# A change to a kernel

A Trainium2 kernel in raw Bass. Each change is traced through the code before it is run; then its result is given, and at the end why.

## The inputs

From the reference program:

~~~python
D_MODEL = 1024
BATCH = 1
SEQ = 256
DEPTH = 2
GRID_W = 64
CTX_LEN = 256
D_MIX = D_MODEL
EPS = 1e-6
LB_FLOOR = 1e-30
NEG_BIG = -1e4
A_HEADS = 4
A_HD = 64
A_WIDTH = A_HEADS * A_HD
CHUNK = 64
B_GROUPS = 4
B_WIDTH = D_MIX // 4
B_GW = B_WIDTH // B_GROUPS
POOL_WINDOWS = (2, 4, 8, 16)
C_HEADS = 8
C_KV_HEADS = 2
C_HD = 64
C_WIDTH = C_HEADS * C_HD
C_KV_WIDTH = C_KV_HEADS * C_HD
Q_BLOCK = 128
ROPE_THETA = 10000.0
N_EXPERTS = 16
N_GROUPS = 4
E_PER_GROUP = N_EXPERTS // N_GROUPS
TOP_K = 2
D_EXPERT = D_MODEL // 2
IN_SIZES = (A_WIDTH, A_WIDTH, A_WIDTH, A_WIDTH, A_WIDTH, B_WIDTH, C_WIDTH, C_KV_WIDTH, C_KV_WIDTH)
IN_COLS = 5 * A_WIDTH + B_WIDTH + C_WIDTH + 2 * C_KV_WIDTH
kernel_name = "hybrid_hgrn2_pool_gqa_grouped_moe_dit"
_drawn_inputs = setup_inputs
def setup_inputs(seed: int = 0) -> dict:
    key = jax.random.key(seed)
    ks = jax.random.split(key, 21)
    def nrm(k, shape, s):
        return jax.random.normal(k, shape, jnp.float32) * s
    return {
        "x": nrm(ks[0], (BATCH, SEQ, D_MODEL), 1.0),
        "c": nrm(ks[1], (BATCH, D_MODEL), 1.0),
        "ctx": nrm(ks[2], (BATCH, CTX_LEN, D_MODEL), 1.0),
        "c_ctx": nrm(ks[3], (D_MODEL,), 1.0),
        "w_mod": nrm(ks[4], (DEPTH, D_MODEL, 6 * D_MODEL), 0.5 * D_MODEL ** -0.5),
        "b_mod": nrm(ks[5], (DEPTH, 6 * D_MODEL), 0.02),
        "norm1_g": 1.0 + nrm(ks[6], (DEPTH, D_MODEL), 0.05),
        "norm2_g": 1.0 + nrm(ks[7], (DEPTH, D_MODEL), 0.05),
        "w_in": nrm(ks[8], (DEPTH, D_MODEL, IN_COLS), D_MODEL ** -0.5),
        "w_out": nrm(ks[9], (DEPTH, D_MIX, D_MODEL), D_MIX ** -0.5),
        "hgrn_lb": nrm(ks[10], (DEPTH, 2, A_WIDTH), 1.0),
        "hgrn_norm_g": 1.0 + nrm(ks[11], (DEPTH, A_HD), 0.05),
        "pool_w": nrm(ks[12], (DEPTH, B_GROUPS, B_GW, B_GW), B_GW ** -0.5),
        "pool_scale": 1.0 + nrm(ks[13], (DEPTH, B_WIDTH), 0.05),
        "q_norm_g": 1.0 + nrm(ks[14], (DEPTH, C_HD), 0.05),
        "k_norm_g": 1.0 + nrm(ks[15], (DEPTH, C_HD), 0.05),
        "router_w": nrm(ks[16], (D_MODEL, N_EXPERTS), D_MODEL ** -0.5),
        "router_b": nrm(ks[17], (N_EXPERTS,), 0.01),
        "moe_w_gate": nrm(ks[18], (DEPTH, N_EXPERTS, D_MODEL, D_EXPERT), D_MODEL ** -0.5),
        "moe_w_up": nrm(ks[19], (DEPTH, N_EXPERTS, D_MODEL, D_EXPERT), D_MODEL ** -0.5),
        "moe_w_down": nrm(ks[20], (DEPTH, N_EXPERTS, D_EXPERT, D_MODEL), D_EXPERT ** -0.5),
    }
def setup_inputs(seed=0):
    import zlib
    import numpy as np
    out = dict(_drawn_inputs(seed))
    spreads = {}
    factors = {'q_norm_g': 3.849,
     'k_norm_g': 8.0,
     'hgrn_lb': 3.827,
     'hgrn_norm_g': 3.914,
     'pool_scale': 3.199}
    for name, (base, spread) in spreads.items():
        noise = np.random.default_rng([zlib.crc32(name.encode()), seed]).standard_normal(out[name].shape)
        drawn = base * np.exp(spread * noise) if base else spread * noise
        out[name] = __import__('jax').numpy.asarray(drawn.astype(out[name].dtype))
    for name, factor in factors.items():
        out[name] = (out[name] * factor).astype(out[name].dtype)
    return out
~~~

## The kernel

This version passes the check below. Parts that the changes do not touch are left out, as marked.

~~~python
def build(nc, T, debug=None):
    import concourse.bass as bass
    from concourse import mybir
    from concourse.alu_op_type import AluOpType as ALU
    from contextlib import ExitStack
    f32, i32, u32, u8 = mybir.dt.float32, mybir.dt.int32, mybir.dt.uint32, mybir.dt.uint8
    ACT, AX = mybir.ActivationFunctionType, mybir.AxisListType.X
    P = 128
    D = T["x"].shape[-1]
    SEQ, CTX = T["x"].shape[1], T["ctx"].shape[1]
    L = T["w_mod"].shape[0]
    KD = D // P
    HD = 64
    TT = SEQ + CTX
    NT = TT // P
# ... lines 16 to 22 left out
    LEVELS = [1, 2, 4, 8, 16, 32, 64]
    SLAB = KD * 512
    NMOD, NIN, NWO = 6 * D // 512, 5, D // 512
    NSL = NMOD + NIN + NWO
    QK = 640
    NEG = -1e30
    ctx = ExitStack()
    with ctx:
# ... lines 31 to 34 left out
        x_sb = sb("x_sb", [P, NT, D])
        mod = sb("mod", [P, 6, D])
        ring = sb("ring", [P, 2, SLAB])
        actT = sb("actT", [P, KD, TT])
        rows = sb("rows", [P, NT, D])
        arena = sb("arena", [P, 22528])
        ident = sb("ident", [P, P])
        before = sb("before", [P, P])
        ones = sb("ones", [P, P])
        headsep = sb("headsep", [P, P])
        masks = sb("masks", [P, len(LEVELS), P], u8)
        rope = sb("rope", [P, SEQ // P, 2, HD])
        invcnt = sb("invcnt", [P, 2, SEQ])
        gain_qk = sb("gain_qk", [P, 2, HD])
        cmix = sb("cmix", [P, KD, P])
        gain_o = sb("gain_o", [P, HD])
# ... lines 51 to 55 left out
        idx = sb("idx", [P, 2, NT], u32)
        offs = sb("offs", [P, NE + 4], i32)
        ps = [ctx.enter_context(nc.psum_tensor(f"bank{i}", [P, 512], f32)) for i in range(8)]
        X_s = nc.dram_tensor("expert_in", [2 * TT + CAP, D], f32).ap()
        Y_s = nc.dram_tensor("expert_out", [2 * TT + CAP, D], f32).ap()
        def cut(tensor, start):
            at = [start]
            def take(n):
                at[0] += n
                return tensor[:, at[0] - n:at[0]]
            return take
        take = cut(arena, 0)
        q_t = take(1024).rearrange("p (c t) -> p c t", c=2)
        f_t = [take(1024), take(1024)]
        v_a = take(1024).rearrange("p (j c) -> p j c", j=NT)
        g_a = take(1024).rearrange("p (j c) -> p j c", j=NT)
        qkv = take(3072).rearrange("p (j c) -> p j c", j=NT)
        dpool = take(1024).rearrange("p (c t) -> p c t", c=2)
# ... lines 74 to 95 stand in the diff
        junk = take(2 * D).rearrange("p (a n) -> p a n", a=2)
        ZW = 272
# ... lines 98 to 104 stand in the diff
        xe = take(2 * D).rearrange("p (b n) -> p b n", b=2)
        xeT = take(KD * P).rearrange("p (k s) -> p k s", k=KD)
        sgl = take(FE)
        act_e = take(FE)
        aT = take(KF * P).rearrange("p (k s) -> p k s", k=KF)
        y_e = take(D)
        wtmp, junk2 = sgl, y_e
        yg = arena[:, 0:4 * 2 * D].rearrange("p (i c n) -> p i c n", i=4, c=2)
        take = cut(small, 0)
        cond = take(2 * KD).rearrange("p (a k) -> p a k", a=2)
        ss = take(NT)
        rstd = take(NT)
        mhalf = take(64)
        ssq = take(NT * 10).rearrange("p (j h) -> p j h", j=NT)
        rsq = take(NT * 10).rearrange("p (j h) -> p j h", j=NT)
# ... lines 120 to 132 left out
        def proj_groups(l):
            lat = range(tiles_of(l))
            return ([("cq", j) for j in lat] + [("ck", j) for j in range(NT)]
                    + [("q", 0), ("q", 1), ("f", (0, 0)), ("f", (0, 1)), ("f", (1, 0)), ("f", (1, 1))] + [("v", j) for j in range(NT)]
                    + [("b", 0), ("b", 1)] + [("g", j) for j in lat])
        def tiles_of(l):
            return NT if l == 0 else SEQ // P
        PROJ = [proj_groups(l) for l in range(L)]
# ... lines 141 to 143 left out
        m_ = lambda l, a: [("m", l, s) for s in a]
        w_ = lambda k, l, a: [(k, l, s) for s in a]
        IN_ORDER = (3, 4, 0, 1, 2)
        RING = (m_(0, range(5)) + w_("i", 0, IN_ORDER) + m_(0, range(5, 11)) + w_("o", 0, range(NWO)) + m_(0, [11]) + m_(1, [0, 1, 2])
                + m_(1, range(3, 8)) + w_("i", 1, IN_ORDER) + m_(1, [8, 9]) + w_("o", 1, range(NWO)) + m_(1, [10, 11]))
        RING_LOOP = [RING.index(("m", 1, 3)), len(RING)]
        AMONG = [{5: 5, 11: 6, 17: 7, 24: 8}, {8: 8}]
        AFTER_ATTN = [9, 9]
        IN_STATES = [[10], []]
        ROUTER_MODS = [[(1, 0), (1, 1), (1, 2)], [(1, 10), (1, 11)]]
        def wanted_half(l, z, w, a):
            if l == 0:
                return z.rearrange("p (n a w) -> p n a w", a=2, w=w)[:, :, a, :]
            return z.rearrange("p (c t) -> p c t", c=2)[:, :, 0:SEQ].rearrange("p c (n a w) -> p c n a w", a=2, w=w)[:, :, :, a, :]
        def wanted_q(l, z, tot, w, a, b):
            if l == 0:
                nb = 1024 // (2 * w)
                return wanted_half(l, z, w, a), tot.rearrange("p (n a) -> p n a", a=2)[:, :, b:b + 1].broadcast_to([P, nb, w])
# ... lines 162 to 167 stand in the diff
            return 6 + s % 2 if (l, s) in [(0, a) for a in range(5)] + [(1, a) for a in range(3, 8)] else 7
        def mod_free(l, s):
            m = NMOD * l + s
            return m - 1 if mod_bank(l, s) != mod_bank(*divmod(m - 1, NMOD)) else m
# ... lines 172 to 181 stand in the diff
        ml = [sem(f"s_expert_slab{i}") for i in range(6)]
        class Eng:
            def __init__(self, eng):
                self.e, self.n = eng, {}
            def up(self, name, k=1):
                self.n[name] = self.n.get(name, 0) + k
                return self.n[name]
            def wait(self, name, value):
                self.e.wait_ge(S[name], value)
            def next(self, name, k=1):
                self.e.wait_ge(S[name], self.up(name, k))
            def lag(self, name, value):
                if value > 0:
                    self.e.wait_ge(S[name], value)
            def step(self, ins, name):
                ins.then_inc(S[name], 1)
                self.e.wait_ge(S[name], self.up(name))
# ... lines 199 to 201 left out
        def long_lists(eng, l):
            n_max = eng.value_load(offs[0:1, NE + 2:NE + 3], min_val=0, max_val=TT)
            return eng.If(n_max > LONG_FROM)
        @block.sync
        def _(sp):
            E = Eng(sp)
            n = [0]
            def slabs(upto):
                while n[0] < upto:
                    kind, l, c = RING[n[0]]
                    width = 256 if (kind, c) == ("i", 4) else 512
                    cols = slice(512 * c, 512 * c + width)
# ... lines 214 to 217 left out
                    E.lag("slab_used", n[0] - 1)
# ... lines 219 to 225 left out
            for l in range(L):
# ... lines 227 to 252 left out
                with sp.Fori(0, NE // 2 - 1) as i:
                    for u in range(2):
# ... lines 255 to 257 left out
                        sp.wait_ge(S["xtr2"], i * 2 + ((NE + 1) * l + u + 1))
                        expert_rows(i * 2 + (2 + u), u)
                E.wait("xtr2", (NE + 1) * l + NE - 1)
# ... lines 261 to 278 left out
            for i in range(SEQ // P):
                E.wait("comb_p" if i % 2 else "comb", NT // 2 + 1)
# ... lines 281 to 283 left out
        def _(pool):
# ... lines 285 to 290 left out
            E.step(g.memset(mhalf, -0.5), "pstep")
# ... lines 292 to 294 left out
            for l in range(L):
                nt2 = NT if l == 0 else SEQ // P
                E.next("rstd_d")
                powr(rstd[:, 0:NT], ss[:, 0:NT], None, "rstd_p")
                M = 8
                E.wait("ht", PH[l])
                for z in Z:
                    E.step(g.memset(z[:, :, :, :], 0.0), "zbuf")
                E.next("kq_d")
                powr(rsq, ssq, None, "qk_p")
                E.next("bpool", 2)
                n_ = ZW - 1
                E.step(g.tensor_tensor(Z[1][:, :, :, 0:n_], Z[0][:, :, :, 0:n_], Z[0][:, :, :, 1:n_ + 1], ALU.add), "pstep")
                x0 = lambda p0, c: Z[0][p0:p0 + 64, c, :, M:M + SEQ]
                dv = lambda p0, c: dpool[p0:p0 + 64, c, :].rearrange("p (s t) -> p s t", s=2)
                ic = lambda p0, c: invcnt[p0:p0 + 64, c, :].unsqueeze(1).broadcast_to([64, 2, SEQ])
                def finish(zsum, p0, c, half):
                    E.step(g.tensor_tensor(dv(p0, c), zsum[p0:p0 + 64, c, :, M - half:M - half + SEQ], ic(p0, c), ALU.mult), "pstep")
                    E.step(g.tensor_tensor(dv(p0, c), dv(p0, c), x0(p0, c), ALU.subtract), "dp")
                finish(Z[1], 0, 0, 1)
                n_ -= 2
                E.step(g.tensor_tensor(Z[2][:, :, :, 0:n_], Z[1][:, :, :, 0:n_], Z[1][:, :, :, 2:n_ + 2], ALU.add), "pstep")
                finish(Z[2], 64, 0, 2)
                n_ -= 4
                E.step(g.tensor_tensor(Z[1][:, 1, :, 0:n_], Z[2][:, 1, :, 0:n_], Z[2][:, 1, :, 4:n_ + 4], ALU.add), "pstep")
                finish(Z[1], 0, 1, 4)
# ... lines 321 to 339 stand in the diff
                    E.next("ogn")
                    powr(rsq[:, j, 0:4], ssq[:, j, 0:4], None, "rd_p")
                E.next("rstd_d")
                powr(rstd[:, 0:nt2], ss[:, 0:nt2], None, "rstd_p")
                E.next("slots_d")
                if l == 0:
                    E.wait("ginit", 16)
                tiles = range(NT) if l == 0 else range(SEQ // P)
                for i in tiles:
                    for c in range(2):
                        g.indirect_dma_start(out=X_s, out_offset=bass.IndirectOffsetOnAxis(ap=idx[:, c, i:i + 1], axis=0),
                                             in_=rows[:, i, :], in_offset=None).then_inc(S["scat"], 16)
                E.wait("ystore", 16 * (NE * (l + 1) + 1))
                with long_lists(pool, l):
                    pool.wait_ge(LONG[l]["store"], 16 * NE * tiles_of(l))
                for i in tiles:
                    for c in range(2):
                        g.indirect_dma_start(out=yg[:, i, c, :], out_offset=None, in_=Y_s[0:2 * TT, :],
                                             in_offset=bass.IndirectOffsetOnAxis(ap=idx[:, c, i:i + 1], axis=0)
                                             ).then_inc(gats[i], 16)
                for i in tiles:
                    if i % 2:
                        E.n["comb_v"] = E.n.get("comb_v", 0) + 1
                        E.wait("comb_v", E.n["comb_v"])
                        E.step(g.tensor_tensor(yg[:, i, 0, :], yg[:, i, 0, :], mod[:, 5, :], ALU.mult), "pstep")
                        xt = x_sb[:, (i if l == 0 else 2 * i), :]
                        g.tensor_tensor(xt, xt, yg[:, i, 0, :], ALU.add).then_inc(S["comb_p"], 1)
        @block.tensor
        def _(pe):
            E = Eng(pe)
            mm, tr = nc.tensor.matmul, nc.tensor.transpose
# ... lines 371 to 377 left out
            def rows_transposed(i):
                for kk in range(2):
                    g_ = E.n.get("ht", 0)
                    E.lag("ht_ev", g_ - 1)
                    for k in range(4):
                        last = tr(ps[2 + g_ % 2][:, k * P:(k + 1) * P], rows[:, i, 4 * kk + k::KD], ident[:])
# ... lines 384 to 393 left out
            for l in range(L):
# ... lines 395 to 412 left out
                def qk_turned(j):
# ... lines 414 to 418 left out
                    tr(ps[2 + g_ % 2][:, 0:P], qkr[:, j % 2, 4 * P:5 * P], ident[:]).then_inc(S["qkt"], 1)
                    E.up("qkt")
                E.wait("mod_ev", NMOD * l + (5 if l == 0 else 8))
                gi = 0
                for s in IN_ORDER:
# ... lines 424 to 428 left out
                    for c, j in jobs:
# ... lines 430 to 437 left out
                        if (c, j) == jobs[-1]:
                            pe.wait_ge(S["proj"], E.n["proj"])
                            pe.sem_inc(S["slab_used"], 1)
# ... lines 441 to 443 left out
                E.wait("qkt_ev", E.n["qkt"])
                E.wait("proj_d", E.n["proj"])
                units = [(j, h) for j in range(nt2) for h in range(8)]
                def scores(u):
                    j, h = units[u]
                    a = 64 * (h // 4)
                    g_ = E.n.get("sc", 0)
                    E.lag("sexp", g_ - 2)
                    keys = slice(0, TT) if j < SEQ // P else slice(SEQ, TT)
                    nk = keys.stop - keys.start
                    mm(ps[g_ % 3][:, 0:nk], qT[a:a + 64, h % 4, j * P:(j + 1) * P], kT[a:a + 64, keys],
                       start=True, stop=True).then_inc(S["sc"], 1)
                    E.up("sc")
                def values(u):
                    j, h = units[u]
                    kt = range(NT) if j < SEQ // P else range(SEQ // P, NT)
                    E.next("pnorm")
                    g_ = E.n.get("ptr", 0)
                    E.lag("pt_ev", g_ - 1)
                    for m, _ in enumerate(kt):
                        last = tr(ps[3 + g_ % 2][:, m * P:(m + 1) * P], Pb[:, g_ % 4, m * P:(m + 1) * P], ident[:])
                    last.then_inc(S["ptr"], 1)
                    E.up("ptr")
                    return g_, kt
                def outv(u, g_, kt):
                    j, h = units[u]
                    E.next("pt_ev")
                    E.lag("pv_ev", g_ - 1)
                    for m, t_ in enumerate(kt):
                        last = mm(ps[5 + g_ % 2][0:64, 0:P], qkv[:, t_, QK + 64 * (h // 4):QK + 64 * (h // 4) + 64],
                                  PT[:, g_ % 2, m * P:(m + 1) * P], start=(m == 0), stop=(m == len(kt) - 1))
                    last.then_inc(S["pv"], 1)
                    E.up("pv")
# ... lines 477 to 485 left out
                        mod_slab(l, AMONG[l][u])
                    if u < len(units):
                        turned[u] = values(u)
                E.wait("pv_ev", E.n["pv"])
                E.wait("mod_ev", NMOD * l + max(AMONG[l].values()) + 1)
                E.next("dp", 4)
# ... lines 492 to 539 stand in the diff
                            o, hc = ps[j][:, (2 * c + a) * HD:(2 * c + a + 1) * HD], slice(a * HD, (a + 1) * HD)
                            for d in range(2):
                                mm(o, QF[d][:, c * 512 + j * P:c * 512 + (j + 1) * P], S_st[:, d, c, j, hc], start=(d == 0), stop=False)
                            last = mm(o, A_s[:, j, 2 * c + a, :], v_a[:, j, (2 * c + a) * HD:(2 * c + a + 1) * HD], start=False, stop=True)
                    last.then_inc(S["omm"], 1)
                for j in range(nt2):
                    E.next("o_fin")
                    for c in range(2):
                        last = tr(ps[4 + j][:, c * P:(c + 1) * P], osb[:, j, c * P:(c + 1) * P], ident[:])
                    last.then_inc(S["otr"], 1)
                E.next("omix", nt2)
                for s in range(NWO):
                    w = slab_in(("o", l, s))
                    for i in range(nt2):
                        g_ = E.n.get("wo", 0)
                        E.lag("wo_ev", g_ - 3)
                        for k in range(KD):
                            last = mm(ps[g_ % 4][:], actT[:, k, i * P:(i + 1) * P], w[:, k, :], start=(k == 0), stop=(k == KD - 1))
                        last.then_inc(S["wo"], 1)
                        E.up("wo")
                    pe.wait_ge(S["wo"], E.n["wo"])
                    pe.sem_inc(S["slab_used"], 1)
                if l == 0:
                    mod_slab(l, 11)
                E.wait("wo_ev", E.n["wo"])
                def logits(i):
                    E.wait("ht_ev", E.n["ht"] - 2 * (nt2 - 1 - i) if i == nt2 - 1 else E.n["ht"] - 2)
                    for k in range(KD):
                        last = mm(ps[4][:, i * NE:(i + 1) * NE], actT[:, k, i * P:(i + 1) * P], rw[:, k, :],
# ... lines 569 to 579 left out
                for i in range(nt2 + 1):
                    for j in range(min(i + 1, nt2)):
                        lhs = before if j == i else ones
                        last = mm(ps[5][:, i * NE:(i + 1) * NE], lhs[:], oh[:, j, :], start=(j == 0), stop=(j == min(i, nt2 - 1)))
# ... lines 584 to 590 left out
                def x_transposed(u, h):
                    for k in range(4 * h, 4 * h + 4):
                        last = tr(ps[X0 + h][:, (k % 4) * P:(k % 4 + 1) * P], xe[:, u, k::KD], ident[:])
                    last.then_inc(S["xtr2" if h else "xtr"], 1)
# ... lines 595 to 597 left out
                with pe.Fori(0, NE // 2) as i:
                    for u in range(2):
# ... lines 600 to 624 left out
                        pe.wait_ge(S["y_a"], i * 2 + (b17 + u + 1))
# ... lines 626 to 631 left out
                E.wait("y_a", b17 + NE + 1)
# ... lines 633 to 661 left out
                if l == 0:
                    E.wait("mod_ev", NMOD + 3)
# ... lines 664 to 666 left out
        def _(act):
            E = Eng(act)
            A = nc.scalar.activation
            def copy(o, i):
                return A(o, i, ACT.Copy)
            def bias(l, a, b):
                act.dma_start(mod[:, a:b, :].rearrange("p a n -> p (a n)"),
                              T["b_mod"][l:l + 1, a * D:b * D].broadcast_to([P, (b - a) * D])).then_inc(S["modb"], 16)
            def norm_gain(l, name, halves=(0, 1)):
                for h in halves:
                    act.dma_start(gn_half[h], T[name][l:l + 1, 512 * h:512 * h + 512].broadcast_to([P, 512])).then_inc(S["gnb"], 16)
            def gains(l):
                act.dma_start(gain_qk[:, 0, :], T["q_norm_g"][l:l + 1, :].broadcast_to([P, HD])).then_inc(S["gains"], 16)
                act.dma_start(gain_qk[:, 1, :], T["k_norm_g"][l:l + 1, :].broadcast_to([P, HD])).then_inc(S["gains"], 16)
                act.dma_start(gain_o[:], T["hgrn_norm_g"][l:l + 1, :].broadcast_to([P, HD])).then_inc(S["gains"], 16)
# ... lines 682 to 690 left out
            act.dma_start(gn[:, 0, :], T["norm1_g"][0:1, :].broadcast_to([P, D])).then_inc(S["modb"], 16)
            act.dma_start(ident[:], T["k_ident"]).then_inc(S["consts"], 16)
            act.dma_start(before[:], T["k_before"]).then_inc(S["consts"], 16)
            act.dma_start(headsep[:], T["k_headsep"]).then_inc(S["consts"], 16)
# ... lines 695 to 698 left out
            act.dma_start(rb[:], T["router_b"].rearrange("(a e) -> a e", a=1).broadcast_to([P, NE])).then_inc(S["consts"], 16)
# ... lines 700 to 704 left out
            act.dma_start(X_s[2 * TT:2 * TT + CAP, :].rearrange("(a p) d -> p a d", p=P),
                          actT[:].rearrange("p k t -> p (k t)")[:, 0:4 * D].rearrange("p (a d) -> p a d", a=4)).then_inc(S["ginit"], 16)
# ... lines 707 to 711 left out
            E.wait("ginit", 16)
            E.wait("ystore", 16)
            for l in range(L):
                nt2 = NT if l == 0 else SEQ // P
                E.wait("x_in", 32)
                def squares(tiles, ts, jb):
                    for i in range(tiles):
                        if l:
                            E.wait("comb_p" if i % 2 else "comb", i // 2 + 1)
# ... lines 721 to 741 left out
                def qk_out(j):
                    g_ = E.n.get("qkt", 0)
                    E.next("qkt")
                    if j < nt2:
                        E.step(copy(qT[:, :, j * P:(j + 1) * P], ps[g_ % 2][:].rearrange("p (c t) -> p c t", c=4)), "astep")
                    E.step(copy(kT[:, j * P:(j + 1) * P], ps[2 + g_ % 2][:, 0:P]), "qkt_ev")
                for gi, (kind, a) in enumerate(PROJ[l]):
                    g_ = E.n.get("proj", 0)
                    b = ps[4 + g_ % 4]
                    E.next("proj")
                    if kind == "q":
                        E.step(A(q_t[:, a, 0:nt2 * P], b[:, 0:nt2 * P], ACT.Sigmoid), "sgm")
                    elif kind == "f":
                        d, c = a
                        E.step(A(f_t[d][:, c * 512:(c + 1) * 512], b[:], ACT.Sigmoid), "astep")
                        E.step(A(KG[d][:, c * 512:(c + 1) * 512], b[:], ACT.Sigmoid, scale=-1.0), "sgm")
                    elif kind == "g":
                        E.step(A(g_a[:, a, :], b[:, 0:256], ACT.Sigmoid), "sgm")
                    elif kind == "v":
                        E.step(copy(v_a[:, a, :], b[:, 0:256]), "proj_x")
                    elif kind == "b":
                        E.lag("zbuf", 3 * (l + 1))
                        ns = nt2 * P // SEQ
                        E.step(copy(Z[0][:, a, 0:ns, 8:8 + SEQ], b[:, 0:nt2 * P].rearrange("p (s t) -> p s t", s=ns)), "bpool")
                    elif kind == "cq":
                        E.step(copy(qkv[:, a, 0:512], b[:]), "proj_x")
                    elif kind == "ck":
                        E.step(copy(qkv[:, a, 512:768], b[:, 0:256]), "proj_x")
# ... lines 770 to 774 left out
                for u in range(len(units) + 2):
                    if u < len(units):
                        j, h = units[u]
                        nk = TT if j < SEQ // P else CTX
                        g_ = E.n.get("sexp", 0)
                        E.next("scmax")
                        E.lag("ptr", g_ - 3)
                        E.step(A(Pb[:, g_ % 4, 0:nk], ps[g_ % 3][:, 0:nk], ACT.Exp, bias=nmx[:, u:u + 1], scale=HD ** -0.5,
                                 accum_out=rsum[:, u:u + 1]), "sexp")
                    if u >= 2:
                        j, h = units[u - 2]
                        nk = TT if j < SEQ // P else CTX
                        g_ = E.n.get("pt_ev", 0)
                        E.next("ptr")
# ... lines 789 to 814 stand in the diff
                for j in range(nt2):
                    E.next("otr")
                    dst = actT[:, 0:2, :]
                    if l == 0:
                        s_, i0 = j // 2, 2 * (j % 2)
                        dst = dst.rearrange("p c (i s t) -> p c i s t", i=4, s=2)[:, :, i0:i0 + 2, s_, :]
                        src = ps[4 + j][:, 0:256].rearrange("p (c i t) -> p c i t", c=2, i=2)
# ... lines 822 to 824 left out
                    E.step(copy(dst, src), "omix")
                for i in range(nt2):
                    E.next("xdone")
# ... lines 828 to 834 left out
                GB, UB, AB, X0, X1, D0, D1 = 0, 1, 2, 3, 4, 5, 6
                b17, b16 = (NE + 1) * l, NE * l
                E.wait("scat", 16 * 2 * (NT if l == 0 else NT + SEQ // P))
                if l == 0:
                    bias(1, 2, 5)
                    E.wait("gnb", 48)
                    norm_gain(1, "norm1_g", (1,))
# ... lines 842 to 851 stand in the diff
                        A(sgl, ps[GB][:], ACT.Silu).then_inc(S["silu"], 1)
                        act.wait_ge(S["xtr2"], i * 2 + (b17 + u + 2))
                        copy(xeT[:, 4:8, :], ps[X1][:].rearrange("p (k s) -> p k s", k=4)).then_inc(S["xe_a"], 1)
                        act.wait_ge(S["moe_used"], i * 6 + (3 * b16 + 3 * u + 3))
                        act.wait_ge(S["ystore"], i * 32 + 16 * (b16 + u + 1))
                        copy(y_e[:, 0:512], ps[D0][:]).then_inc(S["y_a"], 1)
                        act.wait_ge(S["y_a"], i * 2 + (b17 + u + 2))
                        act.wait_ge(S["y_d"], i * 2 + (b17 + u + 2))
                        at = act.value_load(offs[0:1, bass.ds(i * 2 + u, 1)], min_val=0, max_val=2 * TT)
                        act.dma_start(Y_s[bass.ds(at, P), :], y_e).then_inc(S["ystore"], 16)
                with long_lists(act, l):
                    O, nj = LONG[l], tiles_of(l)
# ... lines 864 to 867 left out
                for i in range(nt2):
                    act.wait_ge(gats[i], 32 * (l + 1))
                    A(yg[:, i, 0, :], yg[:, i, 0, :], ACT.Copy, scale=wts[:, 0, i:i + 1]).then_inc(S["comb_a"], 1)
        @block.vector
        def _(dve):
# ... lines 873 to 876 left out
            def tt(o, a, b, op, name="vstep"):
                E.step(v.tensor_tensor(o, a, b, op), name)
            def conditioning(a, c, name="vstep"):
                E.step(v.tensor_copy(cmix[:, :, 64 * a:64 * a + 64], cond[:, c, :].unsqueeze(2).broadcast_to([P, KD, 64])), name)
            def mod_out(l, s):
                seg, half = s // 2, s % 2
                biases = {(0, 0): 2, (0, 4): 3, (1, 0): 4, (1, 4): 5, (1, 10): 6}
                if (l, s) in biases:
                    E.wait("modb", 16 * biases[l, s])
                if (l, s) in ((1, 2), (1, 3)):
                    E.wait("gnb", 16 * (s + 1))
                if s == 8:
                    E.wait("gnb", 32 + 64 * l)
                E.wait("slab_used", used(("m", l, s)))
                dst = mod[:, seg, 512 * half:512 * half + 512]
                tt(dst, ps[mod_bank(l, s)][:], dst, ALU.add, "mod_ev")
                if seg in (1, 4):
                    gain = gn[:, 0, 512 * half:512 * half + 512] if (l, seg) == (0, 1) else gn_half[half]
                    st(v.scalar_tensor_tensor(out=dst, in0=dst, scalar=1.0, in1=gain, op0=ALU.add, op1=ALU.mult))
                if (l, s) == (1, 3):
                    conditioning(1, 0, "condm")
# ... lines 898 to 915 left out
            for l in range(L):
# ... lines 917 to 935 left out
                def qk_made(j):
# ... lines 937 to 941 left out
                    if j >= 2:
                        E.wait("qkt", NT * l + j - 1)
# ... lines 944 to 960 left out
                for gi, (kind, a) in enumerate(PROJ[l]):
# ... lines 962 to 975 left out
                        E.step(v.tensor_scalar(ks, ks, o_, None, ALU.mult), "proj_d")
# ... lines 977 to 981 left out
                    elif kind == "b":
                        E.next("bpool")
                        dve.sem_inc(S["proj_d"], 1)
                        E.up("proj_d")
                    else:
                        E.next("proj_x")
                        dve.sem_inc(S["proj_d"], 1)
                        E.up("proj_d")
                    if (kind, a) == ("ck", NT - 1):
# ... lines 991 to 1001 left out
                for u in range(len(units) + 3):
                    if u < len(units):
                        j, h = units[u]
                        nk = TT if j < SEQ // P else CTX
                        g_ = E.n.get("sc", 0)
                        E.next("sc")
                        st(v.reduce_max(mx[:, u:u + 1], ps[g_ % 3][:, 0:nk], AX))
                        E.step(v.tensor_scalar(nmx[:, u:u + 1], mx[:, u:u + 1], -HD ** -0.5, None, ALU.mult), "scmax")
                    if 1 <= u <= len(units):
                        j, h = units[u - 1]
                        nk = TT if j < SEQ // P else CTX
                        g_ = E.n.get("sexp", 0)
# ... lines 1014 to 1016 left out
                    if u - 1 in AMONG[l]:
                        mod_out(l, AMONG[l][u - 1])
                    if u >= 3:
                        j, h = units[u - 3]
                        g_ = E.n.get("pv", 0)
# ... lines 1022 to 1024 left out
                            src = src.rearrange("p (i t) -> p i t", i=2)
                        E.step(v.tensor_copy(mixcols(4 + h // 2, 64 * (h % 2), j), src), "pv_ev")
                for c in range(2):
                    E.next("ymm")
                    if l == 0:
                        dst = actT[:, 2 + c, :].rearrange("p (i s t) -> p s i t", i=4, s=2)
                        src = ps[7][:].rearrange("p (s i t) -> p s i t", s=2, i=4)
# ... lines 1032 to 1075 stand in the diff
                            j, jn = ORDER[d][s], ORDER[d][s + 1]
                            tot = tots[d][:, toff - nb + 4 * c + j:toff - nb + 4 * c + j + 1]
                            E.step(v.scalar_tensor_tensor(out=S_st[:, d, c, jn, :], in0=S_st[:, d, c, j, :], scalar=tot,
                                                          in1=U_m[:, s, (2 * d + c) * P:(2 * d + c + 1) * P],
                                                          op0=ALU.mult, op1=ALU.add), "vstep")
                dve.sem_inc(S["stv"], 1)
                for s in IN_STATES[l]:
                    mod_out(l, s)
                for j in range(nt2):
                    E.next("o_ev")
                    tt(osq[:, j, :], osb[:, j, :], osb[:, j, :], ALU.mult)
                    st(v.tensor_reduce(ssq[:, j, 0:4], osq[:, j, :].rearrange("p (h d) -> p h d", d=HD), AX, ALU.add))
                    E.step(v.tensor_scalar(ssq[:, j, 0:4], ssq[:, j, 0:4], 1.0 / HD, EPS, ALU.mult, ALU.add), "ogn")
                for j in range(nt2):
                    E.next("rd_p")
                    o3 = osb[:, j, :].rearrange("p (h d) -> p h d", d=HD)
                    tt(o3, o3, rsq[:, j, 0:4].unsqueeze(2).broadcast_to([P, 4, HD]), ALU.mult)
                    tt(osb[:, j, :], osb[:, j, :], g_a[:, j, :], ALU.mult, "o_fin")
# ... lines 1094 to 1096 left out
                for s in range(NWO):
                    for i in range(nt2):
                        g_ = E.n.get("wo", 0)
                        E.next("wo")
                        cs = slice(512 * s, 512 * s + 512)
                        tt(wtmp, ps[g_ % 4][:], mod[:, 2, cs], ALU.mult, "wo_ev")
                        xt = x_sb[:, (i if l == 0 else 2 * i), cs]
                        tt(xt, xt, wtmp, ALU.add, "xdone" if s == NWO - 1 else "vstep")
                norm_rows(nt2, [i if l == 0 else 2 * i for i in range(nt2)], 3)
                if l == 0:
                    mod_out(l, 11)
                R = cut(rtmp, 0)
                n16, n4 = nt2 * NE, nt2 * NG
                scs = R(64)[:, 0:n16]
                sel, t1, t2, oh1, oh2, msl = (R(64)[:, 0:n16] for _ in range(6))
# ... lines 1112 to 1115 left out
                bc = lambda a, g_, n: a.unsqueeze(2).broadcast_to([P, g_, n])
                E.next("sig")
                tt(r3(sel, NE), r3(scs, NE), rb[:].unsqueeze(1).broadcast_to([P, nt2, NE]), ALU.add)
# ... lines 1119 to 1171 left out
                dve.sem_inc(S["y_d"], 1)
# ... lines 1173 to 1212 left out
def shape_constants(seq, ne, cap):
    import numpy as np
    p = np.arange(128)
    ident = np.eye(128, dtype=np.float32)
    before = (p[:, None] < p[None, :]).astype(np.float32)
    headsep = ((p[:, None] // 64) == (p[None, :] // 64)).astype(np.float32)
    masks = np.stack([((p[:, None] // w) ^ (p[None, :] // w)) == 1 for w in (1, 2, 4, 8, 16, 32, 64)], 1).astype(np.float32)
# ... lines 1220 to 1253 left out
~~~

## The check

Each version is built for the chip and then run in the instruction-level simulator with its race detector on. The run must end, and the outputs must be finite and agree with the reference within bounds. A version can fail by a data race, a semaphore race, a deadlock, NaN or inf, wrong values, a read of memory that it has not written, or a refusal by the build. The simulator fills memory that was never written with NaN and refuses most reads of bytes that still belong to an earlier tile. The race detector takes semaphore waits and drains, with what follows from them, as order. Queue order serves between TensorE's matmuls and transposes, except in the row-tile case below; on another engine it does not order a compute instruction's write after an earlier compute instruction's read, whatever the distance. It also counts as data races, when nothing orders them, two engines on one PSUM bank and 32-partition quadrant, reads included; two matmuls from different row tiles of one tiling mode into one bank and quadrant; and two Pool instructions in which different Q7 cores both read or both write the same 16 partitions, the cores being counted from each operand's start partition. A wait on an engine's compute instruction covers its earlier compute instructions. Most reads of SBUF or PSUM bytes last written under another tensor's name are refused, padding included.

## Change 1, to the kernel above

~~~diff
--- before.py
+++ after.py
@@ -74,22 +74,24 @@
         hg0 = 9 * 1024
         KG = [take(1024), take(1024)]
         QF = [take(1024), take(1024)]
-        ksum = take(1024)
+        qk_same = take(1024)
         tots = [take(1024), take(1024)]
-        pair_buf = take(4096).rearrange("p (b w n) -> p b w n", b=2, w=2)
-        kg_tok = pair_buf.rearrange("p b w n -> p (b w n)")[:, 0:2048].rearrange("p (d c j k) -> p d c j k", d=2, c=2, j=NT)
-        osb = pair_buf.rearrange("p b w n -> p (b w n)")[:, 2048:3072].rearrange("p (j c) -> p j c", j=NT)
-        osq = pair_buf.rearrange("p b w n -> p (b w n)")[:, 3072:4096].rearrange("p (j c) -> p j c", j=NT)
+        KP = [take(1024).rearrange("p (c t) -> p c t", c=2) for _ in range(2)]
+        QP = [take(2048).rearrange("p (c a t) -> p c a t", c=2, a=2) for _ in range(2)]
+        take = cut(arena, hg0 + 7 * 1024)
+        kg_tok = take(2048).rearrange("p (d c j k) -> p d c j k", d=2, c=2, j=NT)
+        osb = take(1024).rearrange("p (j c) -> p j c", j=NT)
+        osq = take(1024).rearrange("p (j c) -> p j c", j=NT)
         S_st = take(2048).rearrange("p (d c j v) -> p d c j v", d=2, c=2, j=NT)
         U_m = arena[:, hg0:hg0 + 1536].rearrange("p (s n) -> p s n", s=3)
         take = cut(arena, hg0 + 2048)
         qkr = take(2 * QK).rearrange("p (b c) -> p b c", b=2)
         swp = take(2 * QK).rearrange("p (b c) -> p b c", b=2)
+        sqk = take(4 * QK).rearrange("p (j c) -> p j c", j=NT)
         qT = take(2048).rearrange("p (c t) -> p c t", c=4)
         kT = take(512)
         Pb = take(2048).rearrange("p (b k) -> p b k", b=4)
         PT = take(1024).rearrange("p (b k) -> p b k", b=2)
-        sqk = take(4 * QK).rearrange("p (j c) -> p j c", j=NT)
         take = cut(arena, 0)
         gn = take(2 * D).rearrange("p (a n) -> p a n", a=2)
         take(KD * P)
@@ -98,7 +100,7 @@
         take = cut(rows[:].rearrange("p a b -> p (a b)"), 0)
         Z = [take(4 * ZW).rearrange("p (c s t) -> p c s t", c=2, s=2) for _ in range(3)]
         A_s = rows[:].rearrange("p j (h t) -> p j h t", t=P)[:, :, 0:4, :]
-        gn_half = [arena[:, 22016:22528], rows[:].rearrange("p a b -> p (a b)")[:, 3264:3776]]
+        gn_half = [arena[:, 22016:22528], rows[:].rearrange("p a b -> p (a b)")[:, 3584:4096]]
         masks_f = rows[:, 0, 0:len(LEVELS) * P]
         take = cut(arena, 0)
         slots = [take(SLAB) for _ in range(3)] + [ring[:, 0, :], ring[:, 1, :]] + [take(SLAB)]
@@ -162,6 +164,8 @@
             nb = SEQ // (2 * w)
             t = tot.rearrange("p (c n) -> p c n", c=2)[:, :, 0:2 * nb].rearrange("p c (n a) -> p c n a", a=2)[:, :, :, b:b + 1]
             return wanted_half(l, z, w, a), t.broadcast_to([P, 2, nb, w])
+        def lane(l, z, w, a):
+            return z[:, :, 0:tiles_of(l) * P].rearrange("p c (n a w) -> p c n a w", a=2, w=w)[:, :, :, a, :]
         def used(key):
             return RING.index(key) + 1
         def mod_bank(l, s):
@@ -172,10 +176,10 @@
         PH = [2 * NT, 6 * NT]
         names = """consts x_in cond_in gains mod_ev condm wl0 wl1 slab_used mod_mm ht ht_ev sqs rstd_d rstd_p rows_d
         proj proj_a proj_d sgm kq_d qk_p qkt qkt_ev sc scmax sexp pnorm ptr pt_ev pv pv_ev
-        zbuf bpool dp ymm ymix tot0 lvcp lvup lvdn lvmm lvA kgt kgt_ev umm umask stv omm o_ev ogn rd_p otr omix wo wo_ev
+        zbuf bpool dp ymm ymix hq zeroed dg dg_ev lvcp lvup lvdn lvmm lvA kgt kgt_ev umm umask stv omm o_ev ogn rd_p otr omix wo wo_ev
         lg sig ohs posm slots_d scat xl0 xl1 xtr xe_d xe_a gate silu up a_d atr aT_d down y_d y_a ystore moe_used
         gat comb out_s vstep astep pstep lbx lbd memz pres
-        ginit repack xdone proj_x condx lvup0 o_fin qk_d2 modb gnb comb_a comb_v comb_p xtr2""".split()
+        ginit repack xdone proj_x condx o_fin qk_d2 modb gnb comb_a comb_v comb_p xtr2""".split()
         S = {n: sem("s_" + n) for n in names}
         gats = [sem(f"s_gathered{i}") for i in range(NT)]
         LONG = [{n: sem(f"s_long{l}_{n}") for n in "x xT w xe gu silu a aT aTe y yh ye store".split()} for l in range(L)]
@@ -321,19 +325,31 @@
                 n_ -= 8
                 E.step(g.tensor_tensor(Z[2][64:128, 1, :, 0:n_], Z[1][64:128, 1, :, 0:n_], Z[1][64:128, 1, :, 8:n_ + 8], ALU.add), "pstep")
                 finish(Z[2], 64, 1, 8)
-                E.next("tot0")
+                E.wait("proj_d", sum(len(PROJ[i]) for i in range(l + 1)))
+                E.wait("qkt", NT * (l + 1))
+                q_flat = q_t.rearrange("p c t -> p (c t)")
+                for d in range(2):
+                    E.step(g.tensor_tensor(QF[d], q_flat, f_t[d], ALU.mult), "pstep")
+                E.step(g.tensor_tensor(qk_same, KG[0], KG[1], ALU.add), "pstep")
+                E.step(g.tensor_tensor(qk_same, qk_same, q_flat, ALU.mult), "hq")
+                E.next("pv_ev", 8 * nt2)
+                for b in range(2):
+                    E.step(g.memset(QP[b][64:128, :, 0, :], 0.0), "zeroed")
+                    E.step(g.memset(QP[b][0:64, :, 1, :], 0.0), "zeroed")
                 tcur = f_t[1]
                 toff = 0
                 for w in LEVELS:
-                    E.next("lvcp", 4)
+                    E.next("lvcp", 2)
                     k = KG[1].rearrange("p (n a w) -> p n a w", a=2, w=w)
                     t = tcur.rearrange("p (n a) -> p n a", a=2)
                     nb = 1024 // (2 * w)
                     q, tq = wanted_q(l, QF[1], tcur, w, 0, 1)
-                    E.step(g.tensor_tensor(q, q, tq, ALU.mult), "pstep")
-                    E.step(g.tensor_tensor(k[:, :, 1, :], k[:, :, 1, :], t[:, :, 0:1].broadcast_to([P, nb, w]), ALU.mult), "pstep")
+                    E.step(g.tensor_tensor(q, q, tq, ALU.mult), "lvup")
+                    E.next("lvcp", 1)
+                    E.step(g.tensor_tensor(k[:, :, 1, :], k[:, :, 1, :], t[:, :, 0:1].broadcast_to([P, nb, w]), ALU.mult), "lvup")
                     tn = tots[1][:, toff:toff + nb]
                     E.step(g.tensor_tensor(tn, t[:, :, 0], t[:, :, 1], ALU.mult), "lvup")
+                    E.up("lvcp", 3)
                     tcur = tn
                     toff += nb
                 for j in range(nt2):
@@ -492,48 +508,48 @@
                 for c in range(2):
                     mm(ps[7][:, 0:nt2 * P], pool_bd[:, c, :], dpool[:, c, 0:nt2 * P], start=True, stop=True).then_inc(S["ymm"], 1)
                     E.next("ymix")
+                E.next("hq")
+                for j in range(nt2):
+                    for c in range(2):
+                        last = mm(ps[4][:, (2 * j + c) * 2:(2 * j + c) * 2 + 2], qk_same[:, c * TT + j * P:c * TT + (j + 1) * P],
+                                  headsep[:, 0::HD], start=True, stop=True)
+                last.then_inc(S["dg"], 1)
                 mod_slab(l, AFTER_ATTN[l])
-                E.next("lvdn")
-                def pair_products(keys, queries, bank0):
-                    for J in range(nt2 // 2):
-                        for m in range(4):
-                            j, c = 2 * J + m // 2, m % 2
-                            for a in range(2):
-                                if m == 0:
-                                    E.lag("lvA", E.n["lvmm"] + a - 2 * nt2 + 1 if "lvmm" in E.n else 0)
-                                last = mm(ps[bank0 + 2 * J + a][:, m * P:(m + 1) * P],
-                                          keys[64 * a:64 * a + 64, c, j * P:(j + 1) * P],
-                                          queries[64 * a:64 * a + 64, c, j * P:(j + 1) * P], start=True, stop=True)
-                                if m == 3:
-                                    last.then_inc(S["lvmm"], 1)
-                        E.up("lvmm", 2)
-                pair_products(ksum.rearrange("p (c t) -> p c t", c=2), q_t, 0)
-                E.wait("mod_ev", NMOD * l + AFTER_ATTN[l] + 1)
                 for v, w in enumerate(LEVELS):
-                    E.next("lvcp", 4)
-                    pb = pair_buf[:, v % 2].rearrange("p w (c t) -> p w c t", c=2)
-                    pair_products(pb[:, 1], pb[:, 0], 4 * ((v + 1) % 2))
-                E.wait("lvA", E.n["lvmm"])
-                E.next("lvdn", len(LEVELS))
-                E.next("lvup", len(LEVELS))
+                    E.next("lvcp", 6)
+                    if v < 2:
+                        E.next("zeroed", 2)
+                    if v == 1:
+                        E.next("dg_ev")
+                        E.wait("mod_ev", NMOD * l + AFTER_ATTN[l] + 1)
+                    for j in range(nt2):
+                        E.lag("lvA", E.n.get("lvmm", 0) + 1 - 2 * nt2)
+                        for c in range(2):
+                            last = mm(ps[4 * (v % 2) + j][:, c * 2 * P:(c + 1) * 2 * P].rearrange("p (a t) -> p a t", a=2),
+                                      KP[v % 2][:, c, j * P:(j + 1) * P], QP[v % 2][:, c, :, j * P:(j + 1) * P], start=True, stop=True)
+                        last.then_inc(S["lvmm"], 1)
+                        E.up("lvmm")
+                E.wait("lvA", E.n["lvmm"] - nt2)
+                E.next("lvdn", 3 * len(LEVELS))
+                E.next("lvup", 3 * len(LEVELS))
                 for d in range(2):
                     for c in range(2):
                         for j in range(NT):
-                            last = tr(ps[2 * d + c][:, j * P:(j + 1) * P], KG[d][:, c * 512 + j * P:c * 512 + (j + 1) * P], ident[:])
+                            last = tr(ps[4 + 2 * d + c][:, j * P:(j + 1) * P], KG[d][:, c * 512 + j * P:c * 512 + (j + 1) * P], ident[:])
                         last.then_inc(S["kgt"], 1)
                 E.next("kgt_ev", 4)
+                E.wait("lvA", E.n["lvmm"])
                 order = ORDER
                 for s in range(3):
                     for d in range(2):
                         for c in range(2):
                             j = order[d][s]
-                            last = mm(ps[4 + s][:, (2 * d + c) * P:(2 * d + c + 1) * P], kg_tok[:, d, c, j, :],
+                            last = mm(ps[s][:, (2 * d + c) * P:(2 * d + c + 1) * P], kg_tok[:, d, c, j, :],
                                       v_a[:, j, c * P:(c + 1) * P], start=True, stop=True)
                     last.then_inc(S["umm"], 1)
                 for s in IN_STATES[l]:
                     mod_slab(l, s)
                 E.next("stv")
-                E.wait("lvA", E.n["lvmm"])
                 for j in range(nt2):
                     for c in range(2):
                         for a in range(2):
@@ -789,26 +805,23 @@
                         E.lag("pv", g_ - 1)
                         E.step(copy(PT[:, g_ % 2, 0:nk], ps[3 + g_ % 2][:, 0:nk]), "pt_ev")
                 E.wait("pv", E.n["pt_ev"])
-                E.next("lvup0")
+                E.next("hq")
                 for v, w in enumerate(LEVELS):
-                    if v:
-                        E.next("lvdn")
-                        E.next("lvup")
-                    else:
-                        E.next("lvdn")
                     if v >= 2:
-                        E.wait("lvmm", 32 * l + nt2 * v)
-                    Ko, kf, kb = (z.rearrange("p (n a w) -> p n a w", a=2, w=w) for z in (pair_buf[:, v % 2, 1, :], *KG))
-                    Qo = pair_buf[:, v % 2, 0, :]
-                    for o, i_ in ((wanted_half(l, Qo, w, 1), wanted_half(l, QF[0], w, 1)),
-                                  (wanted_half(l, Qo, w, 0), wanted_half(l, QF[1], w, 0)),
-                                  (Ko[:, :, 0, :], kf[:, :, 0, :]), (Ko[:, :, 1, :], kb[:, :, 1, :])):
-                        copy(o, i_).then_inc(S["lvcp"], 1)
-                E.up("lvdn")
-                E.up("lvup")
+                        E.wait("lvmm", len(LEVELS) * NT * l + nt2 * (v - 1))
+                    for z, done in ((1, "lvup"), (0, "lvdn")):
+                        qf, kg = (y.rearrange("p (c t) -> p c t", c=2) for y in (QF[z], KG[z]))
+                        for a in range(2):
+                            if v and a == 0:
+                                E.wait(done, 3 * (len(LEVELS) * l + v - 1) + 1)
+                            hs = slice(64 * a, 64 * a + 64)
+                            copy(lane(l, QP[v % 2][hs, :, a, :], w, 1 - z), lane(l, qf[hs], w, 1 - z)).then_inc(S["lvcp"], 1)
+                        if v:
+                            E.wait(done, 3 * (len(LEVELS) * l + v - 1) + 2)
+                        copy(lane(l, KP[v % 2], w, z), lane(l, kg, w, z)).then_inc(S["lvcp"], 1)
                 for b in range(4):
                     E.next("kgt")
-                    E.step(copy(kg_tok[:, b // 2, b % 2], ps[b][:].rearrange("p (j k) -> p j k", j=NT)), "kgt_ev")
+                    E.step(copy(kg_tok[:, b // 2, b % 2], ps[4 + b][:].rearrange("p (j k) -> p j k", j=NT)), "kgt_ev")
                 for j in range(nt2):
                     E.next("omm")
                     E.step(copy(osb[:, j, :], ps[j][:, 0:256]), "o_ev")
@@ -842,10 +855,7 @@
                     gains(1)
                 act.wait_ge(S["xtr2"], b17 + 1)
                 copy(xeT[:, 4:8, :], ps[X1][:].rearrange("p (k s) -> p k s", k=4)).then_inc(S["xe_a"], 1)
-                if l == 0:
-                    act.sem_inc(S["y_a"], 1)
-                else:
-                    act.sem_inc(S["y_a"], 1)
+                act.sem_inc(S["y_a"], 1)
                 with act.Fori(0, NE // 2) as i:
                     for u in range(2):
                         act.wait_ge(S["moe_used"], i * 6 + (3 * b16 + 3 * u + 1))
@@ -1032,44 +1042,37 @@
                     else:
                         dst, src = actT[:, 2 + c, 0:SEQ], ps[7][:, 0:SEQ]
                     E.step(v.tensor_scalar(dst, src, pool_sc[:, c:c + 1], None, ALU.mult), "ymix")
-                mod_out(l, AFTER_ATTN[l])
-                qflat = q_t.rearrange("p c t -> p (c t)")
-                tt(ksum, KG[0], KG[1], ALU.add)
-                tt(QF[0], qflat, f_t[0], ALU.mult)
-                tt(QF[1], qflat, f_t[1], ALU.mult, "lvdn")
-                dve.sem_inc(S["lvup0"], 1)
-                dve.sem_inc(S["tot0"], 1)
-                def bank_scores(b):
-                    J, a = b // 2, b % 2
-                    return (A_s.rearrange("p j (c a) t -> p j c a t", a=2)[:, 2 * J:2 * J + 2, :, a, :])
-                b4 = lambda m_: m_.unsqueeze(1).unsqueeze(1).broadcast_to([P, 2, 2, P])
-                for b in range(nt2):
-                    E.next("lvmm")
-                    E.step(v.tensor_tensor(bank_scores(b), ps[b][:].rearrange("p (j c t) -> p j c t", j=2, c=2),
-                                           b4(ident[:]), ALU.mult), "lvA")
+                E.next("dg")
+                E.next("hq")
+                E.step(v.tensor_tensor(A_s[:, 0:nt2], ident[:].unsqueeze(1).unsqueeze(1).broadcast_to([P, nt2, 4, P]),
+                                       ps[4][:, 0:4 * nt2].rearrange("p (j h) -> p j h", h=4).unsqueeze(3).broadcast_to([P, nt2, 4, P]),
+                                       ALU.mult), "dg_ev")
                 tcur, toff = f_t[0], 0
                 for lv, w in enumerate(LEVELS):
                     nb = 1024 // (2 * w)
-                    E.next("lvcp", 4)
+                    E.next("lvcp", 5)
                     q, tq = wanted_q(l, QF[0], tcur, w, 1, 0)
                     k = KG[0].rearrange("p (n a w) -> p n a w", a=2, w=w)
                     t = tcur.rearrange("p (n a) -> p n a", a=2)
-                    tt(q, q, tq, ALU.mult)
-                    tt(k[:, :, 0, :], k[:, :, 0, :], t[:, :, 1:2].broadcast_to([P, nb, w]), ALU.mult)
+                    tt(q, q, tq, ALU.mult, "lvdn")
+                    E.next("lvcp", 1)
+                    tt(k[:, :, 0, :], k[:, :, 0, :], t[:, :, 1:2].broadcast_to([P, nb, w]), ALU.mult, "lvdn")
                     tn = tots[0][:, toff:toff + nb]
                     tt(tn, t[:, :, 0], t[:, :, 1], ALU.mult, "lvdn")
                     tcur, toff = tn, toff + nb
-                    for b in range(nt2):
+                    if lv == 0:
+                        mod_out(l, AFTER_ATTN[l])
+                    for j in range(nt2):
                         E.next("lvmm")
-                        E.step(v.copy_predicated(bank_scores(b), b4(masks[:, lv, :]),
-                                                 ps[4 * ((lv + 1) % 2) + b][:].rearrange("p (j c t) -> p j c t", j=2, c=2)), "lvA")
-                E.wait("lvup", len(LEVELS) * (l + 1))
+                        E.step(v.copy_predicated(A_s[:, j], masks[:, lv, :].unsqueeze(1).broadcast_to([P, 4, P]),
+                                                 ps[4 * (lv % 2) + j][:].rearrange("p (h t) -> p h t", h=4)), "lvA")
+                E.wait("lvup", 3 * len(LEVELS) * (l + 1))
                 E.wait("kgt_ev", 4 * (l + 1))
                 for d in range(2):
                     st(v.memset(S_st[:, d, :, ORDER[d][0], :], 0.0))
                 for s in range(3):
                     E.next("umm")
-                    tt(U_m[:, s, :].rearrange("p (a v) -> p a v", a=4), ps[4 + s][:].rearrange("p (a v) -> p a v", a=4),
+                    tt(U_m[:, s, :].rearrange("p (a v) -> p a v", a=4), ps[s][:].rearrange("p (a v) -> p a v", a=4),
                        headsep[:].unsqueeze(1).broadcast_to([P, 4, P]), ALU.mult)
                     for d in range(2):
                         for c in range(2):
~~~

### Trace

1. Hunks, in order.
 - Arena: ksum becomes qk_same; pair_buf goes; KP and QP arrive; kg_tok, osb, osq and S_st are cut again at hg0+7168; sqk moves before qT.
 - gn_half[1] moves to rows 3584:4096.
 - lane() is added.
 - Semaphores: hq, zeroed, dg, dg_ev in; tot0, lvup0 out.
 - Pool: computes QF and qk_same, zeroes parts of QP, takes finer lvcp/lvup steps.
 - PE: diagonal into bank 4, level products into banks 4*(v%2)+j, kgt into 4..7, umm into 0..2.
 - ACT: six copies a level; kgt_ev from bank 4+b; an if with equal branches is merged.
 - DVE: A_s from the diagonal, mod_out(9) inside level 0, lvdn three a level, U_m from ps[s].

2. Arena columns. hg0=9216. KG 9216–11264, QF –13312, qk_same –14336, tots –16384, KP –18432, QP –22528: exactly the arena's end. The second cut gives kg_tok 16384–18432, osb –19456, osq –20480, S_st –22528, their former places. The attention cut gives qkr 11264–12544, swp –13824, sqk –16384, qT –18432, kT –18944, Pb –20992, PT –22016; gn_half[0] is 22016–22528, so these are disjoint.

3. Pool now writes QF and qk_same while attention runs. Does that hit qkr, swp or sqk in use? Pool waits `E.wait("qkt", NT * (l + 1))`. The last transpose of each j carries `then_inc(S["qkt"], 1)`, so 4 then 8 covers all PE reads of qkr. The rope work that reads swp must precede the qkr those transposes consume, although its lines are left out. sqk feeds ssq, and Pool has already met kq_d. The proj_d value is the summed group count, the same total PE uses through `E.n["proj"]`; q_t, f_t and KG are therefore final.

4. QP zeroing covers kT, Pb, PT and gn_half[0]. `E.next("pv_ev", 8 * nt2)` asks 32, then 48; DVE gives one pv_ev per unit, 32 and 16. PE's reads of kT, Pb and PT precede pv, hence pv_ev. mod_out(8), the gn_half[0] reader, runs at u=25 (layer 0) or u=9 (layer 1), before DVE's last pv_ev. Each memset is an E.step, so two Pool memsets with shifted core mapping are separated by a wait.

5. ACT's first copies. KP[0] lies on qT and QP[0] on kT and Pb. `E.wait("pv", E.n["pt_ev"])` and `E.next("hq")` stand before them; all score reads precede the last pv. ACT's data halves ([0:64], a=0 and [64:128], a=1) do not meet the zeroed halves. At v=1 the copies into QP[1] also follow lvup, which follows Pool's pv_ev wait, so the gn_half[0] read is behind them.

6. lvcp by hand. Per level ACT increments: 1, 2 = QF[1] copies, 3 = KG[1], 4, 5 = QF[0], 6 = KG[0]. At level 0 Pool waits 2 and rewrites QF[1], waits 3 and rewrites KG[1], then adds 3 to its count, 6. DVE waits 5, then 6. At level 1 Pool waits 8, 9 and DVE 11, 12; at level 6 they are 38, 39 and 41, 42. Layer 1 starts at 42 everywhere. Only ACT, a strict FIFO per the Trainium skill's PSUM page, increments lvcp.

7. The reverse direction. At v=1, layer 0, ACT waits lvup 1 before copying QF[1], lvup 2 before KG[1], and likewise for lvdn. At v=6 the values are 16 and 17. Layer 1, v=1 gives 22 and 23, after a layer total of 21. Pool and DVE give three steps a level, in q, k, tot order. PE's `E.next(..., 3 * len(LEVELS))` and DVE's `E.wait("lvup", 3 * len(LEVELS) * (l + 1))` ask 21 and 42.

8. Double buffering. lvmm rises nt2 per level. ACT at v=2 waits 4 (layer 0), level 0's products; v=6 waits 20, level 4's. Layer 1's base is 28, and v=2 waits 30. PE's lag at v=2, j=0 is 8+1-8=1, the first lvA; in layer 1, 32+1-4=29, the first lvA of that layer. Both match the same bank two levels earlier. zeroed is met at 2 (v=0) and 4 (v=1), then 6 and 8.

9. PSUM. dg uses bank 4 after pv_ev, which implies pt_ev freed it. mod_slab(9) uses bank 7 after both ymix waits. Level 0 uses banks 0..nt2-1. Level 1 needs dg_ev and `mod_ev` 10 first, which frees 4 and 7. Level 6 ends in banks 0..3. kgt into 4..7 waits lvA up to `E.n["lvmm"] - nt2`, covering level 5. umm into 0..2 follows the full lvA wait. mod_slab(0,10) in bank 7 follows kgt_ev; otr into bank 7 follows o_fin, which DVE issues after mod_out(10). omm follows stv, after U_m's reads of banks 0..2.

10. Could mod_out(9) deadlock? PE issues mod_slab(9) before the level loop, and DVE reaches mod_out after lvcp 6, which needs only hq and pv. PE's v=1 wait on mod_ev is then served. hq needs only projections and qkt. No cycle appears.

11. rows. Z ends at 3264 and A_s tile 3 is 3072–3584. The late mod_out(9) reads 3584–4096, clear of both; the old range would have collided with A_s. The loads' waits are left out; both ranges lie in tile 3, and a printed reload waits for scat. A_s over Z is ordered by hq, after every finish().

12. Values. QP's zero half makes a K=128 product select one head: column block 2c+a, matching `A_s[:, j]` as (h t). KP takes lane 0 from KG[0] and lane 1 from KG[1], and queries take the opposite lanes, as the deleted copies did. The diagonal is sum over a head of (KG[0]+KG[1])*q: `headsep[:, 0::HD]` gives columns for partitions below and above 64, column (2j+c)*2+a. This equals the removed diagonal product. headsep's consts wait on PE is left out, but PE follows DVE's ymix after constants have been used. Layer 1's columns past 256 in q_t are stale but never selected.

13. Legality and initial bytes. Every KP and QP column read is written by both lanes plus memset. The diagonal multiply has one PSUM input and three free dims, like the removed one. Two start groups per bank use disjoint columns and neither accumulates, so clearing bits is harmless. Level products use full 128 rows, so no row-tile conflict arises.

14. Reuse at the end: kg_tok over KP follows kgt, after all level matmuls; S_st over QP[1] follows kgt_ev; U_m over KG follows lvup, kgt_ev and umm.

15. No fault was found. The riskiest access is Pool's early write of QF and qk_same over qkr, swp and sqk, closed by `E.wait("qkt", NT * (l + 1))`. The forecast is a pass, with the unprinted rope and gain-load lines as remaining doubt.

Verdict before the run: it passes the check (chance of passing: 83 in 100).

### Result

The version passed the check.

## Why change 1 passed

A near version failed with a data race:

~~~text
RaceCondition: Serialization hazard (Pool instruction with Q7 core 0 writing SBUF partitions 64-79 then Pool instruction with Q7 core 4 writing SBUF partitions 64-79): the earlier instruction is Pool instruction #33 and engine Pool is only synchronized with Pool instructions through #30 when the current instruction issues; two Q7 cores both reading, or both writing, the same 16 SBUF partitions at the same time can corrupt data and hang the Pool engine (seen on trn2 hardware). Make the Pool engine wait for the earlier instruction's completion before it issues the current one.
Earlier instruction:
[cut]
~~~

From that version to this one:

~~~diff
--- before.py
+++ after.py
@@ -335,6 +335,6 @@
                 E.next("pv_ev", 8 * nt2)
                 for b in range(2):
-                    g.memset(QP[b][64:128, :, 0, :], 0.0).then_inc(S["zeroed"], 1)
-                    g.memset(QP[b][0:64, :, 1, :], 0.0).then_inc(S["zeroed"], 1)
+                    E.step(g.memset(QP[b][64:128, :, 0, :], 0.0), "zeroed")
+                    E.step(g.memset(QP[b][0:64, :, 1, :], 0.0), "zeroed")
                 tcur = f_t[1]
                 toff = 0
~~~

The most fragile place is Pool's zeroing of QP. The two memsets of each pass start at different partitions: `QP[b][64:128, :, 0, :]` at 64 and `QP[b][0:64, :, 1, :]` at 0. In a Pool compute instruction the Q7 cores are counted from the operand's start partition, so partitions 64-79 belong to core 0 in the first and to core 4 in an instruction that starts at 0 and reaches them.

The near version issued the four memsets with `.then_inc(S["zeroed"], 1)` and no Pool wait. Its message names an earlier instruction with core 0 writing partitions 64-79, then core 4 writing the same, with Pool synchronized only through #30 while the earlier one is #33. The earlier is likely the last memset starting at 64 (b=1). The later one is cut from the message; likely it is the first full-width Pool write of the level loop, `E.step(g.tensor_tensor(q, q, tq, ALU.mult), "lvup")`, since the memsets starting at 0 end at partition 63.

Here each memset is `E.step(g.memset(...), "zeroed")`, which increments and then makes Pool wait for that value. The deciding rule, on cores sharing 16 partitions, comes from the message and the check; the Trainium skill's GPSIMD page adds that consecutive Pool instructions are no barrier between cores.

On a chip. No chip run of this version is shown, and a pass in the simulator leaves that open.

The trace in hindsight. The forecast was right. Step 4 decided it: "Each memset is an E.step, so two Pool memsets with shifted core mapping are separated by a wait" names the closing line. It is incomplete: the two memsets of one pass cover disjoint partitions, and the wait also parts the memset starting at 64 from the next full-width Pool write. Step 15 ranked the early write of QF as riskiest, while the near run broke at the zeroing.

Step 13's "three free dims" holds for the diagonal multiply's (j, h, t).

The recounted numbers hold: arena end 22528, lvcp 42 a layer, lvup 21 a layer, lag values 1 and 29, lvmm waits 4, 20 and 30.

Steps 3, 11 and 12 rested partly on left-out lines (rope, gain loads, the constants wait); the simulator pass settles those doubts for the checker.

To carry over. When a change adds Pool instructions on a partition sub-range, count the Q7 cores from each operand's start partition and check that Pool itself waits for each one, or drains, before its next instruction that also writes (or, after a read, also reads) the same 16 partitions from another start.
